# A change to a kernel

A Trainium2 kernel in Tile for eight cores. Each change is traced through the code before it is run; then its result is given, and at the end why.

## The inputs

From the reference program:

~~~python
D_MODEL = 1024
BATCH = 1
SEQ = 1024
DEPTH = 1
MEM_LEN = 256
HEAD_DIM = 64
N_DIFF_HEADS = 4
DIFF_V_DIM = 2 * HEAD_DIM
N_FOX_HEADS = 8
N_MEM_HEADS = 4
MEM_HEAD_DIM = D_MODEL // N_MEM_HEADS
D_FF = 4 * D_MODEL
N_BUCKETS = 32
MAX_DISTANCE = 128
Q_BLOCK = 128
EPS = 1e-6
DIFF_QK_W = N_DIFF_HEADS * 2 * HEAD_DIM
DIFF_V_W = N_DIFF_HEADS * DIFF_V_DIM
FOX_W = N_FOX_HEADS * HEAD_DIM
IN_SPLITS = [DIFF_QK_W, DIFF_QK_W, DIFF_V_W, FOX_W, FOX_W, FOX_W, N_FOX_HEADS, D_MODEL, D_MODEL]
IN_COLS = int(sum(IN_SPLITS))
IN_OFFSETS = [int(v) for v in np.cumsum(IN_SPLITS)[:-1]]
kernel_name = "hybrid_diff_fox_gated_block"
_drawn_inputs = setup_float32
def setup_float32(seed: int = 0) -> dict:
    key = jax.random.key(0)
    ks = jax.random.split(key, 24)
    n = lambda k, shape, s: jax.random.normal(k, shape, jnp.float32) * s
    gain = lambda k, shape: 1.0 + 0.02 * jax.random.normal(k, shape, jnp.float32)
    L = DEPTH
    return {
        "x": n(ks[0], (BATCH, SEQ, D_MODEL), 1.0),
        "mem": n(ks[1], (BATCH, MEM_LEN, D_MODEL), 1.0),
        "w_in": n(ks[2], (L, D_MODEL, IN_COLS), D_MODEL ** -0.5),
        "b_forget": 3.0 + n(ks[3], (L, N_FOX_HEADS), 1.0),
        "lambda_q1": n(ks[4], (L, HEAD_DIM), 0.1),
        "lambda_k1": n(ks[5], (L, HEAD_DIM), 0.1),
        "lambda_q2": n(ks[6], (L, HEAD_DIM), 0.1),
        "lambda_k2": n(ks[7], (L, HEAD_DIM), 0.1),
        "g_subln": gain(ks[8], (L, DIFF_V_DIM)),
        "rel_bias": n(ks[9], (N_BUCKETS, N_DIFF_HEADS), 0.5),
        "w_diff_out": n(ks[10], (L, DIFF_V_W, D_MODEL), DIFF_V_W ** -0.5),
        "w_fox_out": n(ks[11], (L, FOX_W, D_MODEL), FOX_W ** -0.5),
        "w_o": n(ks[12], (L, D_MODEL, D_MODEL), D_MODEL ** -0.5),
        "g_mix": gain(ks[13], (L, D_MODEL)),
        "g_mem_q": gain(ks[14], (L, D_MODEL)),
        "g_mem_kv": gain(ks[15], (L, D_MODEL)),
        "w_q_mem": n(ks[16], (L, D_MODEL, D_MODEL), D_MODEL ** -0.5),
        "w_kv_mem": n(ks[17], (L, D_MODEL, 2 * D_MODEL), D_MODEL ** -0.5),
        "w_o_mem": n(ks[18], (L, D_MODEL, D_MODEL), D_MODEL ** -0.5),
        "g_mlp": gain(ks[19], (L, D_MODEL)),
        "w1": n(ks[20], (L, D_MODEL, D_FF), D_MODEL ** -0.5),
        "w2": n(ks[21], (L, D_FF, D_MODEL), D_FF ** -0.5),
        "g_final": gain(ks[22], (D_MODEL,)),
    }
def setup_float32(seed=0):
    import zlib
    import numpy as np
    out = dict(_drawn_inputs(seed))
    spreads = {}
    factors = {'lambda_k1': 4.16,
     'lambda_q2': 4.423,
     'g_subln': 6.323,
     'g_mix': 3.188,
     'g_mem_q': 8.0,
     'g_mem_kv': 8.0,
     'g_mlp': 9.74,
     'g_final': 7.952}
    for name, (base, spread) in spreads.items():
        noise = np.random.default_rng([zlib.crc32(name.encode()), seed]).standard_normal(out[name].shape)
        drawn = base * np.exp(spread * noise) if base else spread * noise
        out[name] = __import__('jax').numpy.asarray(drawn.astype(out[name].dtype))
    for name, factor in factors.items():
        out[name] = (out[name] * factor).astype(out[name].dtype)
    return out
def setup_inputs():
    return {k: jnp.asarray(v).astype(jnp.bfloat16) for k, v in setup_float32(0).items()}
~~~

## The kernel

This version passes the check below. Parts that the changes do not touch are left out, as marked.

~~~python
import math
import numpy as np
import ml_dtypes
import concourse.bass as bass
import concourse.tile as tile
from concourse import mybir
from concourse.kernels.custom_comms.operand import DstId, remote_transfer
from concourse.libnrt import PhysicalAddress, get_dma_mask_from_physical, logical_to_physical_core_id
BF = mybir.dt.bfloat16
F32 = mybir.dt.float32
R32 = mybir.dt.float32r
F16 = mybir.dt.float16
AF = mybir.ActivationFunctionType
OP = mybir.AluOpType
AX = mybir.AxisListType
P = 128
D = 1024
NB = 8
EPS = 1e-6
BIG = 1e30
LAMBDA_INIT = 0.8 - 0.6
GROUPS = [list(range(8))]
ARMS = 256
def input_shard_spec():
    return {
        "rel_bias": (None, ("core_a", "core_b")),
        "b_forget": (None, ("core_a", "core_b", "hbm")),
    }
def _bf(a):
    return np.ascontiguousarray(a.astype(ml_dtypes.bfloat16))
def _buckets(dist):
    dist = np.maximum(dist, 0)
    d = np.maximum(dist, 1).astype(np.float32)
    large = 16 + (np.log(d / np.float32(16)) / np.float32(np.log(128 / 16)) * np.float32(16)).astype(np.int32)
    large = np.minimum(large, 31)
    return np.where(dist < 16, dist, large)
def _const_tables():
    eye = np.eye(P, dtype=np.float32)
    anti = eye[::-1].copy()
    k = np.arange(P)
    mask = np.where(k[None, :] >= k[:, None], 0.0, -BIG).astype(np.float32)
    half = np.zeros((P, 4, P), np.float32)
    half[:64, 0:2] = anti.reshape(2, 64, P).transpose(1, 0, 2)
# ... lines 44 to 50 left out
    cb = np.concatenate([eye, sel, half.reshape(P, -1)], axis=1)
    upper = np.where(k[:, None] <= k[None, :], 1.0, 0.0).astype(np.float32)
    cf = np.concatenate([8.0 * upper, np.full((P, P), 8.0, np.float32)], axis=1)
    n = np.arange(384) - 127
    oh = np.zeros((33, 384), np.float32)
    bk = _buckets(n)
    for i, (dd, b) in enumerate(zip(n, bk)):
        if dd < 0:
            oh[32, i] = -BIG
        else:
            oh[b, i] += 8.0
            oh[31, i] -= 8.0
    return _bf(cb), np.ascontiguousarray(cf), _bf(oh)
def kernel(tc, ins, outs):
# ... lines 65 to 70 left out
    gscr = nc.dram_tensor("gscr", [1, 384], BF, kind="Internal")
# ... lines 72 to 74 left out
    const = tc.alloc_tile_pool(name="const", bufs=1)
    wpool = tc.alloc_tile_pool(name="wpool", bufs=9)
    psum = tc.alloc_tile_pool(name="psum", bufs=1, space=bass.MemoryType.PSUM)
    turn = {"n": 0, "split": False}
    def bank(cols, dt, name, scores):
        if not turn["split"]:
            scores = turn["n"] % 4 != 3
            turn["n"] += 1
        return psum.tile([P, cols], dt, tag="s" if scores else "o", bufs=6 if scores else 2, name=name)
    def ps(name, scores=False):
        return bank(512, F32, name, scores)
    def psb(name, dt=F16):
        return bank(1024, dt, name, False)
    early = tc.alloc_tile_pool(name="early", bufs=1)
    gmx = const.tile([8, P], BF, name="gmx")
    nc.scalar.dma_start(out=gmx[:], in_=ins["g_mix"][0].rearrange("(k p) -> k p", p=P))
    ohs = const.tile([33, 384], BF, name="ohs")
    nc.scalar.dma_start(out=ohs[:], in_=oh_d[:, :])
    tabs = const.tile([33, 1], BF, name="tabs")
    nc.vector.memset(tabs[:], 1.0)
    nc.scalar.dma_start(out=tabs[0:32, :], in_=ins["rel_bias"][:, :])
    idt = const.tile([P, P + NB], BF, name="idt")
    nc.scalar.dma_start(out=idt[:], in_=cb_d[:, 0:P + NB])
    identb = idt[:, 0:P]
    xts = [early.tile([P, D], BF, tag="xt", bufs=5, name="xt") for b in range(NB)]
    def load_x(b):
        nc.sync.dma_start(out=xts[b][:], in_=x[b * P:(b + 1) * P, :])
    wb = early.tile([P, NB, 449], BF, tag="wbt", name="wb")
    def wcols(c0, c1, off):
        nc.sync.dma_start(out=wb[:, :, c0:c1], in_=w_in[:, off].rearrange("(k p) c -> p k c", p=P))
# ... lines 105 to 120 left out
    QT = early.tile([P, D], R32, name="QT")
    KT = early.tile([P, D], R32, name="KT")
    Vall = early.tile([P, NB, 3, 65], F16, name="Vall")
    zf = early.tile([P, NB], F32, name="zf")
    rx = early.tile([P, NB], F32, name="rx")
    sx = early.tile([P, NB], F32, name="sx")
    nc.vector.memset(Vall[:, :, :, 64:65], 1.0)
    rcs = early.tile([P, P], BF, name="rcs")
    nc.vector.memset(rcs[:], 0.0)
    cs = early.tile([P, P], BF, name="cs")
    nc.vector.memset(cs[:], 0.0)
    CT = early.tile([P, P], BF, name="CT")
    nmax = early.tile([P, 2, NB], F32, name="nmax")
    mpart = early.tile([P, 2, NB, 2], F32, name="mpart")
    logf = early.tile([P, NB], F32, name="logf")
    incl = early.tile([P, NB], F32, name="incl")
    ones8 = early.tile([P, NB], F32, name="ones8")
    nc.vector.memset(ones8[:], 1.0)
    osend = const.tile([P, NB, 192], F16, name="osend")
    orecv = const.tile([P, NB, 192], F16, name="orecv")
    xTs = [None, None]
    order = {}
    lo, hi = slice(0, 64), slice(64, 128)
    bfor = const.tile([P, 1], BF, name="bfor")
    nc.gpsimd.dma_start(out=bfor[:], in_=ins["b_forget"][0:1, :].broadcast_to((P, 1)))
    cb = const.tile([P, 4 * P], BF, name="cb")
    nc.sync.dma_start(out=cb[:], in_=cb_d[:, P + NB:5 * P + NB])
    cf = const.tile([P, 2 * P], F32, name="cf")
    nc.sync.dma_start(out=cf[:], in_=cf_d[:, :])
    gin = const.tile([25, P], BF, name="gin")
# ... lines 151 to 153 left out
    lqk = const.tile([P, 4, 64], BF, name="lqk")
    for i, nm in enumerate(("lambda_q1", "lambda_k1", "lambda_q2", "lambda_k2")):
        nc.gpsimd.dma_start(out=lqk[:, i, :], in_=ins[nm][0:1, :].broadcast_to((P, 64)))
    gfin = const.tile([P, D], BF, name="gfin")
    ident = const.tile([P, P], F16, name="ident")
# ... lines 159 to 161 left out
    sel = const.tile([P, NB, P], BF, name="sel")
    xown = const.tile([P, D], BF, name="xown")
    nc.sync.dma_start(out=xown[:], in_=x[bass.ds(pid * P, P), :])
    mts = []
    for b in range(2):
        mt = early.tile([P, D], BF, tag="xt", bufs=5, name="mt")
# ... lines 168 to 170 left out
    wkv = early.tile([P, NB, 256], BF, name="wkv")
# ... lines 172 to 175 left out
    def after(op, dep, why):
        tc.add_manual_dep(op.ins, dep.ins.name, mybir.DependencyInfo(mybir.DependencyClass.Sync, mybir.DependencyReason.DATA), reason=why)
        return op
    def behind(op, dep):
        tc.add_manual_dep(op.ins, dep.ins.name, mybir.DependencyInfo(mybir.DependencyClass.NoSync, mybir.DependencyReason.SCHED_ONLY), reason="order")
    def wload(t, src, r0, nk, c0, ncol):
        h = nk // 2
        for i in range(2):
            r = r0 + i * h * P
            d = nc.sync.dma_start(
                out=t[:, i * h:(i + 1) * h, :], in_=src[r:r + h * P, c0:c0 + ncol].rearrange("(k p) c -> p k c", p=P))
            if len(wdmas) == 8:
                after(d, order["p"], "the probabilities have their room")
            if len(wdmas) >= 3:
                tc.add_manual_dep(
                    d.ins, wdmas[-3].ins.name, mybir.DependencyInfo(mybir.DependencyClass.Sync, mybir.DependencyReason.DATA),
                    reason="few weight loads in flight")
            if wdmas:
                tc.add_manual_dep(
                    d.ins, wdmas[-1].ins.name, mybir.DependencyInfo(mybir.DependencyClass.NoSync, mybir.DependencyReason.SCHED_ONLY),
                    reason="weights in the order of use")
            if len(wdmas) == 21:
                after(d, order["osend"], "the exchange of the heads goes first")
            wdmas.append(d)
        return t
    def wchunk(src, r0, nk, c0, ncol, name, pool=None):
        if pool is None:
            t = wpool.tile([P, nk, ncol], BF, tag="w", name=name)
        else:
            t = pool.tile([P, nk, ncol], BF, tag="wl", bufs=3, name=name)
        return wload(t, src, r0, nk, c0, ncol)
# ... lines 207 to 209 left out
    def more_weights():
        big = early.tile([P, 2, NB, 512], BF, tag="big", bufs=2, name="wg23")
        wg.extend(wload(big[:, i], w_in, 0, 8, 3080 + 512 * (2 + i), 512) for i in range(2))
        wo.extend(wchunk(ins["w_o"][0], 512 * i, 4, 0, 1024, "wo") for i in range(2))
        wq.extend(wchunk(ins["w_q_mem"][0], 512 * i, 4, 0, 1024, "wq") for i in range(2))
    wo, wq, wom = [], [], []
    mm = nc.tensor.matmul
    nhalf = const.tile([P, 1], F32, name="nhalf")
    nc.gpsimd.memset(nhalf[:], -0.5)
    epst = const.tile([P, 1], F32, name="epst")
# ... lines 220 to 222 left out
    gcm = const.tile([P, 8], F32, name="gcm")
    nc.vector.tensor_scalar(gcm[:], gps[:, 0:8], 32.0, None, op0=OP.mult)
    g_mix = gcm[:]
    wv = early.tile([P, NB, 193], F16, name="wv")
    wqk = early.tile([P, NB, 256], R32, name="wqk")
    def gain(dst, c0, c1, eng):
        eng.tensor_tensor(dst, wb[:, :, c0:c1], g_mix.unsqueeze(2).broadcast_to((P, 8, c1 - c0)), op=OP.mult)
    def row_sumsq(src, ss):
        junk = early.tile([P, D], BF, tag="junk", bufs=1, name="junk")
        nc.scalar.activation(junk[:], src[:], AF.Square, accum_out=ss)
    def rstd_of(ss, rs, n):
        ms = early.tile([P, n], F32, tag="ms", bufs=3, name="ms")
        nc.vector.tensor_scalar(ms[:], ss, D * EPS, None, op0=OP.add)
        nc.gpsimd.tensor_tensor(rs, ms[:], nhalf[:].broadcast_to((P, n)), op=OP.pow)
    def rms_rows(src):
        ss = early.tile([P, 1], F32, tag="ss", bufs=3, name="ss")
        rs = early.tile([P, 1], F32, tag="rs", bufs=3, name="rs")
        row_sumsq(src, ss[:])
        nc.gpsimd.tensor_scalar(ss[:], ss[:], D * EPS, None, op0=OP.add)
        nc.gpsimd.tensor_tensor(rs[:], ss[:], nhalf[:], op=OP.pow)
        xn = early.tile([P, D], F16, tag="xn", bufs=3, name="xn")
        order["xn"] = nc.gpsimd.tensor_scalar(xn[:], src[:], rs[:], None, op0=OP.mult)
        return xn
    def transp8(src, name, dt=F16):
        t = psb(name, dt)
        for k in range(8):
            nc.tensor.transpose(t[:, k * P:(k + 1) * P], src[:, k * P:(k + 1) * P], identb if dt == BF else ident)
        return t
    def bcast(g):
        return g.unsqueeze(2).broadcast_to((P, 8, P))
    def split2(dst, src, shape, nm):
        nc.vector.tensor_copy(dst(0), src)
        nc.vector.tensor_tensor(dst(1), src, dst(0), op=OP.subtract)
    bf32 = early.tile([P, 1], F32, name="bf32")
    nc.vector.tensor_copy(bf32[:], bfor[:])
    def xT_block(b):
        hb = b // 4
        if b % 4 == 0:
            xTs[hb] = early.tile([P, NB, 512], R32, tag="big", bufs=2, name="xT")
        tp = transp8(xts[b], "tp", BF)
        dst = xTs[hb][:, :, (b % 4) * P:(b % 4 + 1) * P]
        src = tp[:].rearrange("p (k t) -> p k t", k=8)
        if b in (1, 4):
            nc.scalar.activation(dst, src, AF.Copy)
        else:
            nc.vector.tensor_copy(dst, src)
        row_sumsq(xts[b], sx[:, b:b + 1])
    v_acc = {}
    def v_mm(b):
        lc = slice((b % 4) * P, (b % 4 + 1) * P)
        v_acc[b] = acc = ps("v")
        n = 193 if b < 4 else 192
        for k in range(8):
            mm(acc[:, 0:n], lhsT=xTs[b // 4][:, k, lc].bitcast(BF)[:, 1::2], rhs=wv[:, k, 0:n], start=(k == 0), stop=(k == 7))
    def z_late():
        acc = ps("zl")
        for b in range(4):
            for k in range(8):
                mm(acc[:, b:b + 1], lhsT=xTs[1][:, k, b * P:(b + 1) * P].bitcast(BF)[:, 1::2], rhs=wv[:, k, 192:193], start=(k == 0), stop=(k == 7))
        zt = early.tile([P, 4], F32, name="zt")
        nc.vector.tensor_tensor(zt[:], acc[:, 0:4], rx[:, 4:8], op=OP.mult)
        nc.vector.tensor_scalar(zf[:, 4:8], zt[:], bf32[:], None, op0=OP.add)
    def v_evac(b):
        nc.scalar.activation(
            Vall[:, b, :, 0:64], v_acc[b][:, 0:192].rearrange("p (g d) -> p g d", g=3), AF.Copy, scale=rx[:, b:b + 1])
        if b < 4:
            nc.vector.tensor_scalar(zf[:, b:b + 1], v_acc[b][:, 192:193], rx[:, b:b + 1], bf32[:], op0=OP.mult, op1=OP.add)
    qk_acc = {}
    def qk_mm(hb, t):
        for w0 in ((128, 0)[t],):
            acc = ps("qk", scores=(hb == 1 and t == 1))
            qk_acc[hb, t] = acc
            for k in range(8):
                mm(acc[:], lhsT=wqk[:, k, w0:w0 + 128], rhs=xTs[hb][:, k, :], start=(k == 0), stop=(k == 7))
    rbc = early.tile([P, 2, 512], F32, name="rbc")
    def r_rows():
        split2(lambda j: rcs[:, 8 * j:8 * j + 8], rx[:], [8], "spr")
        rtp = ps("rtp")
        mm(rtp[:, 0:P], lhsT=rcs[:], rhs=identb, start=True, stop=True)
        RT = early.tile([P, P], BF, name="RT")
        order["RT"] = nc.vector.tensor_copy(RT[:], rtp[:, 0:P])
        return RT
    rbps = {}
    def r_bcast(RT, hb):
        rbps[hb] = rbp = ps("rbp")
        for b in range(4):
            mm(rbp[:, b * P:(b + 1) * P], lhsT=sel[0:64, 4 * hb + b, :], rhs=RT[0:64, :], start=True, stop=True)
        nc.scalar.activation(rbc[:, hb, :], rbp[:], AF.Copy)
    def qk_evac(hb):
        c = slice(512 * hb, 512 * hb + 512)
        for (dst, t) in ((KT, 0), (QT, 1)):
            order["qk"] = nc.vector.tensor_tensor(dst[:, c], qk_acc[hb, t][:], rbc[:, hb, :], op=OP.mult)
    def forget():
        za = early.tile([P, NB], F32, name="za")
        nc.scalar.activation(za[:], zf[:], AF.Abs)
        ze = early.tile([P, NB], F32, name="ze")
        nc.scalar.activation(ze[:], za[:], AF.Exp, scale=-1.0)
        zl = early.tile([P, NB], F32, name="zl")
        nc.scalar.activation(zl[:], ze[:], AF.Ln, bias=1.0)
        after(nc.vector.scalar_tensor_tensor(logf[:], zf[:], 0.0, zl[:], op0=OP.min, op1=OP.subtract), order["RT"], "no wait before it")
    def cumul_mm():
        cps = ps("cps")
        mm(cps[:, 0:8], lhsT=cf[:, 0:P], rhs=logf[:], start=True, stop=True)
        mm(cps[:, 8:16], lhsT=cf[:, P:2 * P], rhs=logf[:], start=True, stop=True)
        tot = early.tile([P, NB], F32, name="tot")
        after(nc.vector.tensor_copy(tot[:], cps[:, 8:16]), order["qk"], "behind the queries")
        nc.vector.tensor_tensor_scan(incl[:], ones8[:], tot[:], 0.0, op0=OP.mult, op1=OP.add)
        excl = early.tile([P, NB], F32, name="excl")
        nc.vector.tensor_tensor(excl[:], tot[:], incl[:], op=OP.subtract)
        c8 = early.tile([P, NB], F32, name="c8")
        nc.vector.tensor_tensor(c8[:], excl[:], cps[:, 0:8], op=OP.subtract)
        split2(lambda j: cs[:, 64 + 8 * j:64 + 8 * j + 8], c8[:], [8], "spc")
        c8r = early.tile([P, NB], F32, name="c8r")
        nc.vector.tensor_tensor(c8r[:], c8[:], cs[:, 64:72], op=OP.subtract)
        order["cs"] = nc.vector.tensor_tensor(cs[:, 80:88], c8r[:], cs[:, 72:80], op=OP.subtract)
    def cumul_T():
        ctp = ps("ctp")
        mm(ctp[:, 0:P], lhsT=cs[:], rhs=identb, start=True, stop=True)
        nc.scalar.activation(CT[:], ctp[:, 0:P], AF.Copy)
    sbank, ploc, tloc, slots = {}, {}, {}, {"n": 0}
    def scores(units):
        seqs, views = [], []
        for hd in "df":
            t = ps("s" + hd, scores=True)
            rows = lo if hd == "d" else hi
            ops, off = [], 0
            for i, part in units:
                qs = slice(i * P, (i + 1) * P)
                k0 = part * 512
                k1 = min((i + 1) * P, k0 + 512)
                w = k1 - k0
                o = off - k0
                ops.append((off, off + w, QT[rows, qs], KT[rows, k0:k1]))
                if hd == "d":
                    for kb, hc in ((i - 1, 128), (i, 0)):
                        if k0 <= kb * P < k1:
                            for h in range(2):
                                ops.append((o + kb * P, o + kb * P + P, hank[:, h, hc:hc + P], half[lo, h, :]))
                else:
                    if k1 == (i + 1) * P:
                        for h in range(2):
                            ops.append((off + w - P, off + w, half[hi, 2 + h, :], half[hi, h, :]))
                    for kb in range(k0 // P, k1 // P):
                        ops.append((o + kb * P, o + kb * P + P, sel[hi, kb, :], CT[hi, :]))
                views.append((i, part, hd, t[:, off:off + w]))
                sbank.setdefault((i, hd), []).append((t[:, off:off + w], k0, w))
                off += w
            seqs.append((t, ops))
        for n in range(max(len(ops) for _, ops in seqs)):
            for t, ops in seqs:
                if n < len(ops):
                    mm(t[:, ops[n][0]:ops[n][1]], lhsT=ops[n][2], rhs=ops[n][3], start=(n == 0), stop=(n == len(ops) - 1))
        for i, part, hd, v in views:
            u = "df".index(hd)
            nc.vector.tensor_reduce(mpart[:, u, i, part:part + 1], v, axis=AX.X, op=OP.max)
        if units[0][0] < 4:
            iu = slice(units[0][0], units[-1][0] + 1, 2)
            nc.vector.tensor_scalar(nmax[:, :, iu], mpart[:, :, iu, 0], -0.125, None, op0=OP.mult)
        for i, part, hd, v in views:
            u = "df".index(hd)
            if part == 1:
                nc.vector.tensor_scalar(
                    nmax[:, u, i:i + 1], mpart[:, u, i, 0:1], mpart[:, u, i, 1:2], -0.125, op0=OP.max, op1=OP.mult)
    def probs(blocks):
        for i in blocks:
            for u in range(2):
                slot, off = (2 * u + i // 2, 512 * (i % 2)) if i < 4 else (2 * (i % 2) + u, 0)
                ploc[i, "df"[u]] = slots["t"][:, slot, off:off + (i + 1) * P]
        for part in range(2):
            for i in blocks:
                for u in range(2):
                    for v, k0, w in sbank[i, "df"[u]][part:part + 1]:
                        order["p"] = nc.scalar.activation(ploc[i, "df"[u]][:, k0:k0 + w], v, AF.Exp, scale=0.125, bias=nmax[:, u, i:i + 1])
    def probs_T(blocks, hd, scalar=False):
        t = psb("pT")
        slot = 4 + slots["n"] % 4
        slots["n"] += 1
        dst = slots["t"][:, slot, :]
        n = 0
        for i in blocks:
            for h in hd:
                tloc[i, h] = dst[:, n * P:(n + i + 1) * P]
                for j in range(i + 1):
                    nc.tensor.transpose(t[:, n * P:(n + 1) * P], ploc[i, h][:, j * P:(j + 1) * P], ident)
                    n += 1
        if scalar:
            nc.scalar.activation(dst[:, 0:n * P], t[:, 0:n * P], AF.Copy)
        else:
            nc.vector.tensor_copy(dst[:, 0:n * P], t[:, 0:n * P])
    def pv(blocks):
        o = ps("o")
        nb = len(blocks)
        seq = []
        for n, i in enumerate(blocks):
            for j in range(i + 1):
                seq.append((195 * n, 195 * n + 130, tloc[i, "d"][:, j * P:(j + 1) * P], Vall[:, j, 0:2, :].rearrange("p a b -> p (a b)"), j == 0, j == i))
            for j in range(i + 1):
                seq.append((195 * n + 130, 195 * n + 195, tloc[i, "f"][:, j * P:(j + 1) * P], Vall[:, j, 2, :], j == 0, j == i))
        for c0, c1, l, r, a, b in seq:
            mm(o[:, c0:c1], lhsT=l, rhs=r, start=a, stop=b)
        o3 = o[:, 0:195 * nb].rearrange("p (g d) -> p g d", g=3 * nb)
        rc = early.tile([P, 6, 1], F32, tag="rc", bufs=2, name="rc")
        nc.vector.reciprocal(rc[:, 0:3 * nb], o3[:, :, 64:65])
        order["osend"] = nc.vector.tensor_tensor(
            osend[:, blocks[0]:blocks[0] + nb, :].rearrange("p n (g d) -> p (n g) d", g=3), o3[:, :, 0:64],
            rc[:, 0:3 * nb].broadcast_to((P, 3 * nb, 64)), op=OP.mult)
    with tc.manual_schedule(engines={mybir.EngineType.PE, mybir.EngineType.Activation}):
        xT_block(0)
        vps = ps("vps")
        mm(vps[0:1, 0:384], lhsT=tabs[:], rhs=ohs[:], start=True, stop=True)
        grow = const.tile([1, 384], BF, name="grow")
        nc.vector.tensor_copy(grow[:], vps[0:1, 0:384])
        nc.gpsimd.dma_start(out=gscr[:, :], in_=grow[:])
        nc.gpsimd.tensor_copy(sel[:], idt[:, P:P + NB].unsqueeze(2).broadcast_to((P, NB, P)))
        hank = const.tile([64, 2, 256], BF, name="hank")
# ... lines 438 to 449 left out
        gcol = const.tile([P, 25], F32, name="gcol")
        nc.vector.tensor_copy(gcol[:], gps[:, 0:25])
        gkv32 = const.tile([P, 8], F32, name="gkv32")
        nc.vector.tensor_scalar(gkv32[:], gcol[:, 8:16], 32.0, None, op0=OP.mult)
        g_mq, _, g_mlp = (gcol[:, 8 * i:8 * i + 8] for i in range(3))
        g_kv = gkv32[:]
        g_sub = gcol[:, 24:25]
        lpr = const.tile([P, 2, 64], F32, name="lpr")
        nc.vector.tensor_tensor(lpr[:], lqk[:, 0::2, :], lqk[:, 1::2, :], op=OP.mult)
        lsum = const.tile([P, 2], F32, name="lsum")
        nc.vector.tensor_reduce(lsum[:], lpr[:], axis=AX.X, op=OP.add)
        lex = const.tile([P, 2], F32, name="lex")
        nc.scalar.activation(lex[:], lsum[:], AF.Exp)
        nlam = const.tile([P, 1], F32, name="nlam")
        nc.vector.scalar_tensor_tensor(nlam[:], lex[:, 1:2], -LAMBDA_INIT, lex[:, 0:1], op0=OP.add, op1=OP.subtract)
        gsub8 = const.tile([P, 1], F32, name="gsub8")
        nc.vector.tensor_scalar(gsub8[:], g_sub, (1.0 - LAMBDA_INIT) * math.sqrt(128.0), None, op0=OP.mult)
        hTo = const.tile([P, NB, P], F16, name="hTo")
        xTo = const.tile([P, NB, P], BF, name="xTo")
# ... lines 469 to 488 left out
        RT = r_rows()
# ... lines 490 to 493 left out
        junk1 = early.tile([P, 1], F32, name="junk1")
# ... lines 495 to 497 left out
        r_bcast(RT, 1)
        tp = transp8(xown, "tpx", BF)
        after(nc.vector.tensor_copy(xTo[:], tp[:].rearrange("p (k t) -> p k t", k=8)), order["cs"], "behind the running sums")
        v_mm(5)
        v_evac(5)
        tph = transp8(xn_own, "tpo")
        v_mm(6)
        cumul_T()
        nc.scalar.activation(hTo[:], tph[:].rearrange("p (k t) -> p k t", k=8), AF.Copy)
        hgain = nc.gpsimd.tensor_tensor(hTo[:], hTo[:], bcast(g_mix), op=OP.mult)
        v_evac(6)
        turn["split"] = True
        slots["t"] = early.tile([P, 8, D], F16, tag="big", bufs=2, name="PP")
        scores([(0, 0), (2, 0)])
        scores([(1, 0)])
        scores([(3, 0)])
        xn_mem = [rms_rows(mts[b]) for b in range(2)]
        qk_mm(1, 0)
        probs([0, 2])
        more_weights()
        probs([1])
        probs([3])
        qk_mm(1, 1)
        qk_evac(1)
        v_mm(7)
        v_evac(7)
        sig = const.tile([P, 2, NB, P], F16, name="sig")
        def gate(n, fs=range(4), acc=None, scores=False):
            acc = acc or ps("gate", scores)
            for f in fs:
                for k in range(8):
                    mm(acc[:, f * P:(f + 1) * P], lhsT=wg[n][:, k, f * P:(f + 1) * P], rhs=hTo[:, k, :], start=(k == 0), stop=(k == 7))
            return acc
        def gate_evac(n, acc):
            gi, hf = n // 2, n % 2
            th = const.tile([P, 512], F32, tag="ge", bufs=1, name="ge")
            o = nc.scalar.activation(th[:], acc[:], AF.Tanh, scale=0.5)
            if n == 2:
                behind(o, order["yb"])
            o = nc.gpsimd.tensor_scalar(
                sig[:, gi, 4 * hf:4 * hf + 4, :].rearrange("p f t -> p (f t)"), th[:], 0.5, 0.5, op0=OP.mult, op1=OP.add)
            if n == 3:
                behind(o, order["pow"])
        memT = early.tile([P, NB, 256], F16, name="memT")
        wkg = early.tile([P, NB, 256], F16, tag="wbt", name="wkg")
        after(nc.gpsimd.tensor_tensor(wkg[:], wkv[:], g_kv.unsqueeze(2).broadcast_to((P, 8, 256)), op=OP.mult), order["xn"], "behind the short ones")
        xgp = const.tile([P, NB, P], F16, name="xgp")
        after(nc.gpsimd.tensor_tensor(xgp[:], xTo[:], bcast(g_mq), op=OP.mult), order["xn"], "behind the short ones")
        scores([(4, 0)])
        scores([(4, 1)])
        probs_T([0, 1], "df", True)
        probs_T([2], "df")
        probs_T([3], "df")
        scores([(5, 0)])
        pv([0, 1])
        pv([2, 3])
        probs([4])
        for i in range(5, 8):
            scores([(i, 1)])
            for hd in "df":
                probs_T([i - 1], hd, hd == "f")
            probs([i])
            if i < 7:
                scores([(i + 1, 0)])
            if i == 5:
                for b in range(2):
                    tp = transp8(xn_mem[b], "tpm")
                    if b:
                        nc.scalar.activation(memT[:, :, b * P:(b + 1) * P], tp[:].rearrange("p (k t) -> p k t", k=8), AF.Copy)
                    else:
                        nc.vector.tensor_copy(memT[:, :, b * P:(b + 1) * P], tp[:].rearrange("p (k t) -> p k t", k=8))
            if i == 6:
                kvmine = const.tile([P, 512], F16, name="kvmine")
                kvall = const.tile([P, 8, 512], F16, name="kvall")
                acc = ps("kacc")
                for k in range(8):
                    mm(acc[:, 0:256], lhsT=wkg[:, k, 0:128], rhs=memT[:, k, :], start=(k == 0), stop=(k == 7))
                nc.vector.tensor_copy(kvmine[:, 0:256], acc[:, 0:256])
                acc = ps("vacc")
                for b in range(2):
                    for k in range(8):
                        mm(acc[:, b * P:(b + 1) * P], lhsT=memT[:, k, b * P:(b + 1) * P], rhs=wkg[:, k, 128:256], start=(k == 0), stop=(k == 7))
                nc.vector.tensor_copy(kvmine[:, 256:512], acc[:, 0:256])
            if i == 7:
                g0 = gate(0, scores=True)
            pv([i - 1])
        for hd in "df":
            probs_T([7], hd, hd == "f")
        gate_evac(0, g0)
        g1 = gate(1, range(2), scores=True)
        pv([7])
        wom.extend(wchunk(ins["w_o_mem"][0], 512 * i, 4, 0, 1024, "wom") for i in range(2))
        after(nc.gpsimd.tensor_scalar(gfin[:], gfin[:], 32.0, None, op0=OP.mult), order["xn"], "behind the short ones")
        turn["split"] = False
        gate(1, range(2, 4), g1)
        gate_evac(1, g1)
        g2 = gate(2)
    with tc.collective(replica_groups=GROUPS, shared_outs=[kvall[:], orecv[:]], sems=2) as cc:
        inc = cc.remote_dma_broadcast_einops(kvall[:], kvmine[:], remote_sem=cc.sems[0], repeat="R p f -> S p R f")
        inc2 = cc.remote_dma_broadcast_einops(orecv[:], osend[:], remote_sem=cc.sems[1], rearrange="R p S f -> S p R f")
        cc.wait_inc(cc.sems[1], inc2, acquire=[orecv[:]])
        cc.wait_inc(cc.sems[0], inc, acquire=[kvall[:]])
    with tc.manual_schedule(engines={mybir.EngineType.PE, mybir.EngineType.Activation}):
        tp = psb("ybt")
        yb = const.tile([P, NB, 64], F16, name="yb")
        order["yb"] = nc.scalar.activation(yb[:], orecv[:, :, 128:192], AF.Copy)
        for k in range(4):
            nc.tensor.transpose(tp[:, k * P:(k + 1) * P], yb[:, 2 * k:2 * k + 2, :].rearrange("p a b -> p (a b)"), ident)
        g3 = gate(3)
        ybT = const.tile([P, 4, P], F16, name="ybT")
        nc.scalar.activation(ybT[:].rearrange("p k t -> p (k t)"), tp[:, 0:512], AF.Copy)
    early.release()
    late = tc.alloc_tile_pool(name="late", bufs=1, reuse_waits="tile")
    w1 = [wchunk(ins["w1"][0], 0, 8, 512 * i, 512, "w1", late if i in (1, 2, 3) else None) for i in range(8)]
    w2 = [wchunk(ins["w2"][0], 1024 * (i % 4), 8, 512 * (i // 4), 512, "w2", late if i in (5, 6, 7) else None) for i in range(8)]
    def rstd_late(dst, ss, d, n):
        ms = late.tile([P, n], F32, tag="msl", bufs=2, name="msl")
        nc.vector.tensor_scalar(ms[:], ss, d * EPS, None, op0=OP.add)
        order["pow"] = nc.gpsimd.tensor_tensor(dst, ms[:], nhalf[:].broadcast_to((P, n)), op=OP.pow)
    ones = late.tile([P, 1], BF, name="ones")
    nc.gpsimd.memset(ones[:], 1.0)
    near = late.tile([P, 3, D], BF, name="near")
    far = late.tile([P, 4, D], BF, name="far")
    yaT = late.tile([P, 4, P], F16, name="yaT")
    mT = late.tile([P, NB, P], F16, name="mT")
    def quarters(name):
        return [ps(name) for _ in range(4)]
    def proj(banks, w, rhs, kh, qs):
        for q in qs:
            for f in range(2):
                c = (2 * q + f) * P
                for k in range(4):
                    mm(banks[q][:, f * P:(f + 1) * P], lhsT=w[kh][:, k, c:c + P], rhs=rhs[:, 4 * kh + k, :],
                       start=(kh == 0 and f == 0 and k == 0), stop=(kh == 1 and f == 1 and k == 3))
    def resid(banks, prev, prevg, g, nm, dt):
        xT = late.tile([P, NB, P], F32, tag=nm + "x", name=nm + "x")
        xg = late.tile([P, NB, P], dt, tag="xg", name=nm + "g")
        xs = late.tile([P, NB, P], BF, tag="xs", name=nm + "s")
# ... lines 636 to 647 left out
    def sumsq(xs, nm):
        sp = ps(nm)
        for k in range(8):
            mm(sp[:, 0:1], lhsT=xs[:, k, :], rhs=ones[:], start=(k == 0), stop=(k == 7))
        return sp
    with tc.manual_schedule(engines={mybir.EngineType.PE, mybir.EngineType.Activation}):
        dd = late.tile([P, 4, P], F32, name="dd")
        nc.vector.scalar_tensor_tensor(dd[:], orecv[:, 1::2, 0:128], nlam[:], orecv[:, 0::2, 0:128], op0=OP.mult, op1=OP.add)
        sq = late.tile([P, 4, P], F32, name="sq")
        s4 = late.tile([P, 4], F32, name="s4")
        nc.vector.tensor_tensor(sq[:], dd[:], dd[:], op=OP.mult)
        nc.vector.tensor_reduce(s4[:], sq[:], axis=AX.X, op=OP.add)
        r4 = late.tile([P, 4], F32, name="r4")
# ... lines 661 to 663 left out
        ya = late.tile([P, 4, P], F16, name="ya")
        yaop = nc.vector.tensor_tensor(ya[:], dd[:], r4[:].unsqueeze(2).broadcast_to((P, 4, P)), op=OP.mult)
        def branch(acc, hf, fs):
            for f in fs:
                for k in range(4):
                    mm(acc[:, f * P:(f + 1) * P], lhsT=wfox[:, k, (4 * hf + f) * P:(4 * hf + f + 1) * P], rhs=ybT[:, k, :], start=(k == 0), stop=(k == 3))
        mbs = []
        def gated(acc, hf):
            mb = late.tile([P, 512], F32, tag="mb", bufs=2, name="mb")
            m = nc.vector.tensor_tensor(mb[:], acc[:], sig[:, 1, 4 * hf:4 * hf + 4, :].rearrange("p f t -> p (f t)"), op=OP.mult)
            behind(m, yaop)
            mbs.append(mb)
        bps = [ps("bps"), ps("bps")]
        branch(bps[0], 0, range(4))
        gated(bps[0], 0)
        branch(bps[1], 1, range(2))
        tp = psb("yat")
        for k in range(4):
            nc.tensor.transpose(tp[:, k * P:(k + 1) * P], ya[:, k, :], ident)
        nc.scalar.activation(yaT[:].rearrange("p k t -> p (k t)"), tp[:, 0:512], AF.Copy, scale=gsub8[:])
        branch(bps[1], 1, range(2, 4))
        gated(bps[1], 1)
        for q in range(4):
            aps = ps("aps")
            for f in range(2):
                for k in range(4):
                    mm(aps[:, f * P:(f + 1) * P], lhsT=wdif[:, k, (2 * q + f) * P:(2 * q + f + 1) * P], rhs=yaT[:, k, :], start=(k == 0), stop=(k == 3))
            ma = late.tile([P, 256], F32, tag="ma", bufs=2, name="ma")
            m = nc.vector.tensor_tensor(ma[:], aps[:, 0:256], sig[:, 0, 2 * q:2 * q + 2, :].rearrange("p f t -> p (f t)"), op=OP.mult)
# ... lines 693 to 697 left out
        for kh in range(2):
            proj(banks, wo, mT, kh, range(4))
        x1, x1g, x1s = resid(banks, xTo, xgp, g_mq, "x1", F16)
        rs1 = late.tile([P, 1], F32, name="rs1")
        nrs1 = late.tile([P, 1], F32, name="nrs1")
        def norm1():
            sp = sumsq(x1s, "ss1")
            rstd_late(rs1[:], sp[:, 0:1], D, 1)
        qT = late.tile([P, NB, P], F16, tag="qT", name="qT")
        pm = late.tile([P, 4, 256], F16, name="pm")
        mx4 = late.tile([P, 4], F32, name="mx4")
        nb4 = late.tile([P, 4], F32, name="nb4")
        sm4 = late.tile([P, 4], F32, name="sm4")
        rc4 = late.tile([P, 4], F32, name="rc4")
        pT = late.tile([P, 8, P], F16, name="pT")
        oT = late.tile([P, NB, P], F16, tag="mT", name="oT")
        qb = quarters("q_")
        def q_copy(q, engine):
            dst = qT[:, 2 * q:2 * q + 2, :].rearrange("p f t -> p (f t)")
            if engine is nc.vector:
                line(nc.vector.tensor_copy(dst, qb[q][:, 0:256]))
            else:
                nc.scalar.activation(dst, qb[q][:, 0:256], AF.Copy)
        def line(op):
            if "line" in order:
                behind(op, order["line"])
            order["line"] = op
        scs = [None, None]
        def logits(pr):
            scs[pr] = sc = ps("sc")
            for h in range(2):
                for kk in range(2):
                    f = 4 * pr + 2 * h + kk
                    mm(sc[:, h * 256:(h + 1) * 256], lhsT=qT[:, f, :], rhs=kvall[:, f, 0:256], start=(kk == 0), stop=(kk == 1))
        def row_max(pr):
            line(nc.vector.tensor_reduce(mx4[:, 2 * pr:2 * pr + 2], scs[pr][:].rearrange("p (h k) -> p h k", h=2), axis=AX.X, op=OP.max))
        def row_exp(pr):
            h2 = slice(2 * pr, 2 * pr + 2)
            line(nc.vector.tensor_scalar(nb4[:, h2], mx4[:, h2], nrs1[:], None, op0=OP.mult))
            for h in range(2):
                hd = 2 * pr + h
                nc.scalar.activation(
                    pm[:, hd, :], scs[pr][:, h * 256:(h + 1) * 256], AF.Exp, scale=rs1[:], bias=nb4[:, hd:hd + 1], accum_out=sm4[:, hd:hd + 1])
        def row_scale(hd):
            line(nc.vector.reciprocal(rc4[:, hd:hd + 1], sm4[:, hd:hd + 1]))
            line(nc.vector.tensor_scalar(pm[:, hd, :], pm[:, hd, :], rc4[:, hd:hd + 1], None, op0=OP.mult))
        def mem_T(pr):
            tp = psb("pt")
            for n in range(4):
                hd, kb = 2 * pr + n // 2, n % 2
                nc.tensor.transpose(tp[:, n * P:(n + 1) * P], pm[:, hd, kb * P:(kb + 1) * P], ident)
            line(nc.vector.tensor_copy(pT[:, 4 * pr:4 * pr + 4, :].rearrange("p n t -> p (n t)"), tp[:, 0:512]))
        def mem_out(pr):
            op = ps("op")
            for f4 in range(4):
                f = 4 * pr + f4
                hd = f // 2
                for kb in range(2):
                    mm(op[:, f4 * P:(f4 + 1) * P], lhsT=kvall[:, f, 256 + kb * P:256 + (kb + 1) * P], rhs=pT[:, 2 * hd + kb, :], start=(kb == 0), stop=(kb == 1))
            nc.scalar.activation(oT[:, 4 * pr:4 * pr + 4, :].rearrange("p f t -> p (f t)"), op[:], AF.Copy)
        proj(qb, wq, x1g, 0, (0, 1, 2))
        proj(qb, wq, x1g, 1, (0, 1))
# ... lines 760 to 764 left out
        row_max(0)
        line(nc.vector.tensor_scalar(rs1[:], rs1[:], 2.0, None, op0=OP.mult))
        line(nc.vector.tensor_scalar(nrs1[:], rs1[:], -1.0, None, op0=OP.mult))
        proj(qb, wq, x1g, 1, (2, 3))
        q_copy(2, nc.scalar)
# ... lines 770 to 781 left out
        x1gm = late.tile([P, NB, P], F32, name="x1gm")
# ... lines 783 to 790 left out
        aT = late.tile([P, 32, P], BF, name="aT")
        def up(c, acc, kh):
            for f in range(4):
                for k in range(4 * kh, 4 * kh + 4):
                    mm(acc[:, f * P:(f + 1) * P], lhsT=w1[c][:, k, f * P:(f + 1) * P], rhs=x2g[:, k, :],
                       start=(kh == 0 and f == 0 and k == 0), stop=(kh == 1 and f == 3 and k == 7))
        def relu2(c, acc):
            rl = late.tile([P, 512], BF, tag="rl", bufs=2, name="rl")
            nc.scalar.activation(rl[:], acc[:], AF.Relu)
            return nc.vector.tensor_tensor(aT[:, 4 * c:4 * c + 4, :].rearrange("p f t -> p (f t)"), rl[:], rl[:], op=OP.mult)
        us = [ps("u"), ps("u")]
        for kh in range(2):
            for c in range(2):
# ... lines 804 to 806 left out
        for c in range(2, 8):
            acc = ps("u")
            up(c, acc, 0)
            up(c, acc, 1)
            last = relu2(c, acc)
            if c < 4:
                ms = nc.gpsimd.memset((near, far)[c - 2][:], 0.0)
                tc.add_manual_dep(
# ... lines 815 to 817 left out
        ms2 = late.tile([P, 1], F32, name="ms2")
        nc.vector.tensor_scalar(ms2[:], sp2[:, 0:1], 1.0 / D, EPS, op0=OP.mult, op1=OP.add)
        rs2 = late.tile([P, 1], F32, name="rs2")
        nc.vector.reciprocal(rs2[:], ms2[:])
        x2b = late.tile([P, NB, P], BF, tag="qT", name="x2b")
        nc.vector.tensor_copy(x2b[:], x2[:])
        tp = psb("x2r", BF)
        for k in range(8):
            nc.tensor.transpose(tp[:, k * P:(k + 1) * P], x2b[:, k, :], identb)
        x2r = late.tile([P, D], BF, tag="sq", name="x2r")
        nc.vector.tensor_copy(x2r[:], tp[:])
        sqw = late.tile([P, 1], F32, name="sqw")
        nc.scalar.activation(sqw[:], epst[:], AF.Sqrt)
        yT = late.tile([P, NB, P], BF, tag="xg", name="yT")
        y = late.tile([P, D], F32, tag="x1x", name="y")
        yg = late.tile([P, D], F32, tag="x2x", name="yg")
        groups = ((4, 7), (7, 8))
        ssy = late.tile([P, 3], F32, name="ssy")
        sb = late.tile([P, 1], F32, name="sb")
        sy = late.tile([P, 1], F32, name="sy")
        ry = late.tile([P, 1], F32, name="ry")
        junk = late.tile([P, D], BF, tag="dd", name="junkl")
        mine = late.tile([P, D], BF, name="mine")
        def y_rows(t, c, acc, g):
            nc.vector.scalar_tensor_tensor(y[t, c], acc, rs2[t], x2r[t, c], op0=OP.mult, op1=OP.add)
            nc.scalar.activation(junk[t, c], y[t, c], AF.Square, accum_out=ssy[t, g:g + 1])
            nc.vector.tensor_tensor(yg[t, c], y[t, c], gfin[t, c], op=OP.mult)
        yp = ps("y")
        for k in range(32):
            mm(yp[:], lhsT=aT[:, k, :], rhs=w2[k // 8][:, k % 8, :], start=(k == 0), stop=(k == 31))
        y_rows(slice(0, P), slice(0, 512), yp[:], 0)
        def cols(h, g, ks=range(32), yp=None):
            f0, f1 = groups[g]
            t = slice(64 * h, 64 * h + 64)
            yp = yp or ps("y")
            for k in ks:
                for f in range(f0, f1):
                    mm(yp[:, (f - f0) * 64:(f - f0 + 1) * 64], lhsT=w2[4 + k // 8][:, k % 8, f % 4 * P:(f % 4 + 1) * P], rhs=aT[:, k, t],
                       start=(k == 0 and f == f0), stop=(k == 31 and f == f1 - 1))
            if ks[-1] == 31:
                nc.vector.tensor_copy(yT[:, f0:f1, t], yp[:, 0:64 * (f1 - f0)].rearrange("p (f t) -> p f t", f=f1 - f0))
            return yp
        def turned(h, g):
            f0, f1 = groups[g]
            t = slice(64 * h, 64 * h + 64)
            tp = psb("yt", BF)
            for f in range(f0, f1):
                nc.tensor.transpose(tp[0:64 * h + 64, (f - f0) * P:(f - f0 + 1) * P], yT[:, f, 0:64 * h + 64], identb)
            y_rows(t, slice(f0 * P, f1 * P), tp[t, 0:(f1 - f0) * P], g + 1)
            if g == 0:
                nc.vector.scalar_tensor_tensor(sb[t], ssy[t, 0:1], D * EPS, ssy[t, 1:2], op0=OP.add, op1=OP.add)
            else:
                nc.scalar.activation(sy[t], ssy[t, 2:3], AF.Sqrt, bias=sb[t])
                nc.vector.reciprocal(ry[t], sy[t])
                nc.vector.tensor_scalar(mine[t, 0:640], yg[t, 0:640], ry[t], None, op0=OP.mult)
                nc.scalar.activation(mine[t, 640:D], yg[t, 640:D], AF.Copy, scale=ry[t])
        a0 = cols(0, 0, range(24))
        a1 = cols(0, 1, range(24))
# ... lines 876 to 921 left out
~~~

## The check

Each version is built for the chip and then run in the instruction-level simulator with its race detector on. The run must end, and the outputs must be finite and agree with the reference within bounds. A version can fail by a data race, a semaphore race, a deadlock, NaN or inf, wrong values, a read of memory that it has not written, or a refusal by the build. The simulator fills memory that was never written with NaN and refuses most reads of bytes that still belong to an earlier tile. Tile gives a tile its slot at its first write; tiles of one tag take their slots in the order in which the code first writes them, while other ready work may be reordered; a deadlock over slots is found when the kernel is built.

## Change 1, to the kernel above

~~~diff
--- before.py
+++ after.py
@@ -340,10 +340,10 @@
         mm(ctp[:, 0:P], lhsT=cs[:], rhs=identb, start=True, stop=True)
         nc.scalar.activation(CT[:], ctp[:, 0:P], AF.Copy)
     sbank, ploc, tloc, slots = {}, {}, {}, {"n": 0}
-    def scores(units):
+    def scores(units, tiles=None):
         seqs, views = [], []
         for hd in "df":
-            t = ps("s" + hd, scores=True)
+            t = tiles["df".index(hd)] if tiles else ps("s" + hd, scores=True)
             rows = lo if hd == "d" else hi
             ops, off = [], 0
             for i, part in units:
@@ -543,44 +543,50 @@
         after(nc.gpsimd.tensor_tensor(wkg[:], wkv[:], g_kv.unsqueeze(2).broadcast_to((P, 8, 256)), op=OP.mult), order["xn"], "behind the short ones")
         xgp = const.tile([P, NB, P], F16, name="xgp")
         after(nc.gpsimd.tensor_tensor(xgp[:], xTo[:], bcast(g_mq), op=OP.mult), order["xn"], "behind the short ones")
-        scores([(4, 0)])
-        scores([(4, 1)])
+        halves4 = [[ps("s" + hd, scores=True) for hd in "df"] for _ in range(3)]
+        scores([(4, 0)], halves4[0])
+        scores([(4, 1), (5, 1)], halves4[2])
+        scores([(5, 0)], halves4[1])
         probs_T([0, 1], "df", True)
         probs_T([2], "df")
         probs_T([3], "df")
-        scores([(5, 0)])
+        probs([4])
         pv([0, 1])
         pv([2, 3])
-        probs([4])
-        for i in range(5, 8):
-            scores([(i, 1)])
-            for hd in "df":
-                probs_T([i - 1], hd, hd == "f")
-            probs([i])
-            if i < 7:
-                scores([(i + 1, 0)])
-            if i == 5:
-                for b in range(2):
-                    tp = transp8(xn_mem[b], "tpm")
-                    if b:
-                        nc.scalar.activation(memT[:, :, b * P:(b + 1) * P], tp[:].rearrange("p (k t) -> p k t", k=8), AF.Copy)
-                    else:
-                        nc.vector.tensor_copy(memT[:, :, b * P:(b + 1) * P], tp[:].rearrange("p (k t) -> p k t", k=8))
-            if i == 6:
-                kvmine = const.tile([P, 512], F16, name="kvmine")
-                kvall = const.tile([P, 8, 512], F16, name="kvall")
-                acc = ps("kacc")
-                for k in range(8):
-                    mm(acc[:, 0:256], lhsT=wkg[:, k, 0:128], rhs=memT[:, k, :], start=(k == 0), stop=(k == 7))
-                nc.vector.tensor_copy(kvmine[:, 0:256], acc[:, 0:256])
-                acc = ps("vacc")
-                for b in range(2):
-                    for k in range(8):
-                        mm(acc[:, b * P:(b + 1) * P], lhsT=memT[:, k, b * P:(b + 1) * P], rhs=wkg[:, k, 128:256], start=(k == 0), stop=(k == 7))
-                nc.vector.tensor_copy(kvmine[:, 256:512], acc[:, 0:256])
-            if i == 7:
-                g0 = gate(0, scores=True)
-            pv([i - 1])
+        probs([5])
+        scores([(6, 0)])
+        probs_T([4], "d")
+        probs_T([4], "f", True)
+        pv([4])
+        scores([(6, 1)])
+        for b in range(2):
+            tp = transp8(xn_mem[b], "tpm")
+            if b:
+                nc.scalar.activation(memT[:, :, b * P:(b + 1) * P], tp[:].rearrange("p (k t) -> p k t", k=8), AF.Copy)
+            else:
+                nc.vector.tensor_copy(memT[:, :, b * P:(b + 1) * P], tp[:].rearrange("p (k t) -> p k t", k=8))
+        probs([6])
+        scores([(7, 0)])
+        probs_T([5], "d")
+        probs_T([5], "f", True)
+        pv([5])
+        scores([(7, 1)])
+        probs([7])
+        kvmine = const.tile([P, 512], F16, name="kvmine")
+        kvall = const.tile([P, 8, 512], F16, name="kvall")
+        acc = ps("kacc")
+        for k in range(8):
+            mm(acc[:, 0:256], lhsT=wkg[:, k, 0:128], rhs=memT[:, k, :], start=(k == 0), stop=(k == 7))
+        nc.vector.tensor_copy(kvmine[:, 0:256], acc[:, 0:256])
+        acc = ps("vacc")
+        for b in range(2):
+            for k in range(8):
+                mm(acc[:, b * P:(b + 1) * P], lhsT=memT[:, k, b * P:(b + 1) * P], rhs=wkg[:, k, 128:256], start=(k == 0), stop=(k == 7))
+        nc.vector.tensor_copy(kvmine[:, 256:512], acc[:, 0:256])
+        probs_T([6], "d")
+        probs_T([6], "f", True)
+        pv([6])
+        g0 = gate(0, scores=True)
         for hd in "df":
             probs_T([7], hd, hd == "f")
         gate_evac(0, g0)
~~~

### Trace

**Step 1, the hunks.**
- Hunk 1: `scores(units, tiles=None)` takes its two PSUM tiles from the caller, else from `ps("s" + hd, scores=True)` (tag "s", 6 banks).
- Hunk 2a: `halves4` names three pairs of "s" tiles. Calls follow in the order (4,0) into pair 0, (4,1)+(5,1) into pair 2, (5,0) into pair 1.
- Hunk 2b: `probs([4])` now stands before `pv([0, 1])`, and `probs([5])` follows `pv([2, 3])`.
- Hunk 2c: the loop over 5 to 7 is unrolled. The memT transposes, `kvmine`, `kvall`, `kacc`, `vacc` and `g0` move. Touched: tags "s" and "o", slots 0 to 7 of `slots["t"]`, `mpart`, `nmax`, `sbank`, `ploc`, `tloc`.

**Step 2, "s" banks.** Do the six tiles of `halves4` ever lack a slot? Earlier "s" tiles are six from scores of blocks 0 to 3, then `qk_mm(1, 1)` as the seventh. The seventh takes the bank freed by `probs([0, 2])`. The six new tiles take banks freed by `probs([0, 2])`, `probs([1])`, `probs([3])` and `qk_evac(1)`, all written earlier in the code. A slot comes at the first write, so pairs 0, 2, 1 take slots in that order, and the order of the `ps` calls does not matter. `scores([(6, 0)])` needs two banks: pair 0 is last read by `probs([4])`, pairs 1 and 2 by `probs([5])`, both earlier. (6,1) and (7,0) take the other four; (7,1) takes banks freed by `probs([6])`; `g0` and `g1` take the two others that it freed. No later instruction is needed to free an earlier one, so no cycle arises.

**Step 3, "o" banks.** `probs_T([0, 1])`, `[2]`, `[3]`, the two `pv`, the transposes and `kacc`/`vacc` each have their evacuation directly after in code. With two banks, the third user waits for a copy that precedes it on ACT or DVE. The copy of `probs_T([0, 1], "df", True)` precedes `probs([4])` on ACT, so ACT does not stand in front of it. Closed.

**Step 4, slots of `slots["t"]`.** Blocks 4 and 6 write probability slots 0 and 1; blocks 5 and 7 write 2 and 3 (`2 * (i % 2) + u`). `probs([4])` and `probs([5])` follow the `probs_T` of blocks 0 to 3. `probs([6])` follows `probs_T([4], ...)`, and `probs([7])` follows `probs_T([5], ...)`. Transposed slots run: [0,1] 4, [2] 5, [3] 6, 4d 7, 4f 4, 5d 5, 5f 6, 6d 7, 6f 4, 7d 5, 7f 6. Slot 4 is rewritten after `pv([0, 1])`, slots 5 and 6 after `pv([2, 3])`, slots 7 and 4 again after `pv([4])`, and 5 and 6 again after `pv([5])`. Every reuse follows its last read in code.

**Step 5, the merged call `[(4, 1), (5, 1)]`, columns.** For i=4: k0=512, k1=640, w=128, o=-512. The KT product lands in 0:128; kb=3 fails `k0 <= kb * P`, kb=4 gives column 0. For i=5: k0=512, k1=768, w=256, off=128, o=-384. The product lands in 128:384; kb=4 at 128, kb=5 at 256; the fox mask at 256:384. In total 384 of 512 fp32 columns are used. Only the first op of each bank has `start`, so the second unit's columns find their bits clear and overwrite, as the Trainium skill's PSUM page states for later groups on disjoint columns. The d and f row tiles write two different banks. The PSUM arithmetic holds.

**Step 6, `sbank` order.** Block 5 now appends the (k0=512, w=256) entry first and k0=0 second. `probs` writes `ploc[...][:, k0:k0 + w]` with the k0 stored in the entry, so both parts still land in their own columns; only their order swaps.

**Step 7, the maxima.** Who writes both parts of `mpart` before `nmax` is formed? The call reduces `mpart[:, u, 4, 1]` and `mpart[:, u, 5, 1]`. Since `units[0][0]` is 4, the first `nmax` branch is skipped. Then, for every view with `part == 1`:
`nc.vector.tensor_scalar(nmax[:, u, i:i + 1], mpart[:, u, i, 0:1], mpart[:, u, i, 1:2], -0.125, op0=OP.max, op1=OP.mult)`.
For i=4 the part 0 cell was written by `scores([(4, 0)])`. For i=5 the cell is `mpart[:, u, 5, 0:1]`, whose only writer is the reduction in `scores([(5, 0)])`, and that call comes after this one in the diff.

**Step 8, can something fill or reorder it?** The declaration `mpart = early.tile([P, 2, NB, 2], F32, name="mpart")` has no memset beside it, unlike `rcs`, `cs` and `ones8`. Nothing earlier needed one: the old order was (5,0), then (5,1). An unseen memset cannot be excluded, but no printed line suggests it. DVE work may be reordered, yet a later write of bytes that an earlier instruction reads is held behind that read, since Tile tracks WAR in code order. So the reduction of (5,0) cannot come first. `early` is bufs=1 with its own tag for `mpart`, so the bytes are untouched NaN fill rather than another tile's data.

Also, `scores([(5, 0)])` has no view with part 1, so `nmax` for block 5 is never recomputed.

**Step 9, what follows from the read.** `probs([5])` takes `bias=nmax[:, u, 5:6]`. With NaN there, row block 5 of both heads becomes NaN and passes through `pv([5])` into `osend`. Should the maximum ignore NaN, the bias would cover only keys 512 to 767, and an Exp into F16 could overflow on larger scores of the first 512 keys. Neither alters that the read comes first.

**Step 10, the other moves.** `memT` is written in both halves before `kacc` and `vacc` read it; `wkg` is written earlier. `kvmine` and `kvall` are created before the collective. `order["osend"]` still ends at `pv([7])`. `probs_T([7])` follows `probs([7])`. These hold.

**Step 11, weighing.** Banks, slots and columns close. The one fault is certain on every schedule: `nmax` of block 5 reads `mpart[:, u, 5, 0]` before any write. The forecast is a failure by a read of never-written memory, whose symptom would be NaN from the fill; the read itself is met first.

Verdict before the run: it reads memory that it has not written, or goes out of bounds (chance of passing: 4 in 100).

### Result

The version read memory that it had not written, or went out of bounds.

~~~text
concourse.bass_interp.WorkerFailure: Worker process crashed during simulation: 1 (exit code 1), 2 (exit code 1), 3 (exit code 1), 4 (exit code 1), 5 (exit code 1), 6 (exit code 1), 7 (exit code 1), 8 (exit code 1)
Worker 1 raised RuntimeError: Attempt to read data for sbuf tensor mpart_154 (id: 29) accessed memory that's uninitialized
(The other workers' errors are in this exception's `raised`, and on stderr.)
~~~

## Trying a fix

Step 7 found this fault: the uninitialized read of `mpart_154` is the `nmax` operation for block 5 taking `mpart[:, u, 5, 0:1]`. The reduction of (5, 0) must come first. Swapping two calls supplies it and keeps the merged bank; blocks 6 and 7 already run part 0 first.

~~~diff
--- before.py
+++ after.py
@@ -546,6 +546,6 @@
         halves4 = [[ps("s" + hd, scores=True) for hd in "df"] for _ in range(3)]
         scores([(4, 0)], halves4[0])
+        scores([(5, 0)], halves4[1])
         scores([(4, 1), (5, 1)], halves4[2])
-        scores([(5, 0)], halves4[1])
         probs_T([0, 1], "df", True)
         probs_T([2], "df")
~~~

Both part 0 cells are now reduced before the merged call forms `nmax` for blocks 4 and 5. The three pairs still need six "s" banks, freed by the same earlier probabilities and `qk_evac(1)`, and no reader stands between the swapped calls. The remaining risk is a second fault in the unrolled tail that the early stop hid, such as a transposed slot; recounting that order finds none, so a pass is likely. Chance of passing: 88 in 100.

The patched version passed the check.

The run confirms that with (5, 0) reduced first no unwritten read is left and the unrolled tail builds and agrees with the reference; the patched version was not run on a chip. The swap cures the fault and keeps the merged bank. It gives up the order of the change: the part 1 matmuls of block 4, on whose scores `nmax` of block 4 and `probs([4])` depend, now come after those of (5, 0) on PE. The test `if part == 1` still relies on call order and could be mended instead.

## Why change 1 failed

The rule comes from the code and the message: a cell is written before it is read. Tile may reorder independent work, but it holds a write behind a read of the same bytes that comes earlier in code, so the later write cannot supply that read.

Before the change, `(5, 0)` was called before `(5, 1)`, so the test `part == 1` came true only when both parts were reduced.

A chip would take leftover SBUF bytes as one operand of the maximum and never recompute `nmax` for block 5, so its Exp bias could be wrong (not run).

The trace in hindsight. Step 7 decided it; step 8 rightly excluded rescue by reordering.

Step 2 is false where it says 'Earlier "s" tiles are six from scores of blocks 0 to 3': before `turn["split"] = True`, `bank` sets `scores = turn["n"] % 4 != 3`, so three of every four `bank` calls take tag "s" as well. Six counts only the scores tiles after the split.

Recounted and right: columns 0:128 and 128:384, 384 of 512, the slot sequence 4 to 7, the k0 and w values. The patched version passed with these columns and slots unchanged.

The result settles step 8's doubt about an unseen memset: those bytes had none. Step 9's remark on a maximum that ignores NaN was a guess, not tested.

To carry over. When calls that each write one part of a result are reordered or merged, check that the code combining the parts still comes after the write of every part: either the order of the calls keeps it so, or the test is keyed to the last part to arrive. A test on a part number is enough only while that part comes last.
